# Order of the last column pieces at the kernel's tail: Vector's copy-out and gain steps against the PE's final accumulation into the token banks

A Trainium2 kernel in raw Bass, reviewed for correctness before it was run.

## The reference

~~~python
import math
import jax, jax.numpy as jnp
from jax import lax
import numpy as np
D_MODEL = 1024
BATCH = 1
SEQ = 256
DEPTH = 1
CHUNK = 64
CONV_WIDTH = 1024
CONV_K = 3
SSM_WIDTH = 512
SSM_GROUP = 16
SSM_GROUPS = SSM_WIDTH // SSM_GROUP
SSM_STATE = 64
DT_MIN = 1e-3
DT_MAX = 1e-1
N_BRANCHES = 2
IN_COLS = 3 * CONV_WIDTH + SSM_WIDTH + N_BRANCHES * D_MODEL
N_EXPERT_GROUPS = 4
EXPERTS_PER_GROUP = 8
N_EXPERTS = N_EXPERT_GROUPS * EXPERTS_PER_GROUP
EXPERT_FF = 512
TOP_K_INNER = 2
EPS = 1e-6
kernel_name = "hybrid_conv_s5_hiermoe_block"
def rms_norm(x, g):
    xf = x.astype(jnp.float32)
    y = xf * lax.rsqrt(jnp.mean(xf * xf, axis=-1, keepdims=True) + EPS)
    return (y * g.astype(jnp.float32)).astype(x.dtype)
def short_conv_branch(xc, bg, cg, conv_w, conv_b, w_out):
    v = cg * xc
    y = lax.conv_general_dilated(
        v, conv_w.astype(v.dtype), window_strides=(1,), padding=[(CONV_K - 1, 0)],
        dimension_numbers=("NWC", "WIO", "NWC"), feature_group_count=CONV_WIDTH)
    y = y + conv_b
    return (bg * y) @ w_out
def _ssm_combine(e1, e2):
    a1, s1 = e1
    a2, s2 = e2
    return a1 * a2, a2 * s1 + s2
def s5_branch(u, a_re, a_im, log_dt, b_re, b_im, c_re, c_im, d_skip, w_glu_a, w_glu_b):
    bsz, length, _ = u.shape
    f32 = jnp.float32
    uf = u.astype(f32).reshape(bsz, length, SSM_GROUPS, SSM_GROUP)
    lam = lax.complex(a_re.astype(f32), a_im.astype(f32))
    dt = jnp.exp(log_dt.astype(f32))[:, None]
    a_bar = jnp.exp(lam * dt)
    b = lax.complex(b_re.astype(f32), b_im.astype(f32))
    b_bar = ((a_bar - 1.0) / lam)[..., None] * b
    bu = lax.complex(jnp.einsum("gnh,blgh->blgn", b_bar.real, uf),
                     jnp.einsum("gnh,blgh->blgn", b_bar.imag, uf))
    a_seq = jnp.broadcast_to(a_bar[None, None], bu.shape)
    _, states = lax.associative_scan(_ssm_combine, (a_seq, bu), axis=1)
    y = (jnp.einsum("ghn,blgn->blgh", c_re.astype(f32), states.real)
         - jnp.einsum("ghn,blgn->blgh", c_im.astype(f32), states.imag))
    y = y.reshape(bsz, length, SSM_WIDTH) + d_skip.astype(f32) * u.astype(f32)
    y = jax.nn.gelu(y).astype(u.dtype)
    return (y @ w_glu_a) * jax.nn.sigmoid(y @ w_glu_b)
def hier_moe(h, w_route_group, b_route_group, w_route_expert, b_route_expert,
             w_gate, w_up, w_down):
    bsz, length, d = h.shape
    t = bsz * length
    hf = h.reshape(t, d)
    f32 = jnp.float32
    pg = jax.nn.softmax((hf @ w_route_group + b_route_group).astype(f32), axis=-1)
    pg_top, g_idx = lax.top_k(pg, 1)
    le = (hf @ w_route_expert + b_route_expert).astype(f32).reshape(t, N_EXPERT_GROUPS, EXPERTS_PER_GROUP)
    le_sel = jnp.take_along_axis(le, g_idx[:, :, None], axis=1)[:, 0]
    pe = jax.nn.softmax(le_sel, axis=-1)
    pe_top, e_idx = lax.top_k(pe, TOP_K_INNER)
    pe_top = pe_top / jnp.sum(pe_top, axis=-1, keepdims=True)
    weights = pg_top * pe_top
    expert_ids = g_idx * EXPERTS_PER_GROUP + e_idx
    combine = jnp.sum(jax.nn.one_hot(expert_ids, N_EXPERTS, dtype=f32) * weights[..., None], axis=1)
    out = jnp.zeros((t, d), f32)
    for e in range(N_EXPERTS):
        a = jax.nn.silu(hf @ w_gate[e]) * (hf @ w_up[e])
        out = out + combine[:, e:e + 1] * (a @ w_down[e]).astype(f32)
    return out.astype(h.dtype).reshape(bsz, length, d)
def setup_inputs(seed: int = 0) -> dict:
    key = jax.random.key(seed)
    ks = jax.random.split(key, 24)
    f32 = jnp.float32
    nrm = lambda k, shape, scale: jax.random.normal(k, shape, f32) * scale
    L_, D = DEPTH, D_MODEL
    G, N, H = SSM_GROUPS, SSM_STATE, SSM_GROUP
    return {
        "x": nrm(ks[0], (BATCH, SEQ, D), 1.0),
        "norm_mix": 1.0 + nrm(ks[1], (L_, D), 0.01),
        "w_in": nrm(ks[2], (L_, D, IN_COLS), D ** -0.5),
        "conv_w": nrm(ks[3], (L_, CONV_K, 1, CONV_WIDTH), CONV_K ** -0.5),
        "conv_b": nrm(ks[4], (L_, CONV_WIDTH), 0.01),
        "w_conv_out": nrm(ks[5], (L_, CONV_WIDTH, D), CONV_WIDTH ** -0.5),
        "ssm_a_re": -0.5 + nrm(ks[6], (L_, G, N), 0.01),
        "ssm_a_im": jnp.pi * jnp.arange(N, dtype=f32)[None, None, :] + nrm(ks[7], (L_, G, N), 0.01),
        "ssm_log_dt": jax.random.uniform(ks[8], (L_, G), f32, math.log(DT_MIN), math.log(DT_MAX)),
        "ssm_b_re": nrm(ks[9], (L_, G, N, H), (2 * H) ** -0.5),
        "ssm_b_im": nrm(ks[10], (L_, G, N, H), (2 * H) ** -0.5),
        "ssm_c_re": nrm(ks[11], (L_, G, H, N), (2 * N) ** -0.5),
        "ssm_c_im": nrm(ks[12], (L_, G, H, N), (2 * N) ** -0.5),
        "ssm_d": nrm(ks[13], (L_, SSM_WIDTH), 1.0),
        "w_glu_a": nrm(ks[14], (L_, SSM_WIDTH, D), SSM_WIDTH ** -0.5),
        "w_glu_b": nrm(ks[15], (L_, SSM_WIDTH, D), SSM_WIDTH ** -0.5),
        "gate_bias": nrm(ks[16], (L_, N_BRANCHES, D), 0.01),
        "w_o": nrm(ks[17], (L_, D, D), D ** -0.5),
        "norm_ffn": 1.0 + nrm(ks[18], (L_, D), 0.01),
        "w_route_group": nrm(ks[19], (L_, D, N_EXPERT_GROUPS), D ** -0.5),
        "b_route_group": nrm(ks[20], (L_, N_EXPERT_GROUPS), 0.01),
        "w_route_expert": nrm(ks[21], (L_, D, N_EXPERTS), D ** -0.5),
        "b_route_expert": nrm(ks[22], (L_, N_EXPERTS), 0.01),
        "w_gate": nrm(jax.random.fold_in(ks[23], 0), (L_, N_EXPERTS, D, EXPERT_FF), D ** -0.5),
        "w_up": nrm(jax.random.fold_in(ks[23], 1), (L_, N_EXPERTS, D, EXPERT_FF), D ** -0.5),
        "w_down": nrm(jax.random.fold_in(ks[23], 2), (L_, N_EXPERTS, EXPERT_FF, D), EXPERT_FF ** -0.5),
        "norm_final": 1.0 + nrm(jax.random.fold_in(ks[23], 3), (D,), 0.01),
    }
def reference(x, norm_mix, w_in, conv_w, conv_b, w_conv_out, ssm_a_re, ssm_a_im, ssm_log_dt,
              ssm_b_re, ssm_b_im, ssm_c_re, ssm_c_im, ssm_d, w_glu_a, w_glu_b, gate_bias, w_o,
              norm_ffn, w_route_group, b_route_group, w_route_expert, b_route_expert,
              w_gate, w_up, w_down, norm_final):
    bsz, length, d = x.shape
    c0, c1, c2, c3 = CONV_WIDTH, 2 * CONV_WIDTH, 3 * CONV_WIDTH, 3 * CONV_WIDTH + SSM_WIDTH
    for l in range(DEPTH):
        h = rms_norm(x, norm_mix[l])
        p = h @ w_in[l]
        xc, bg, cg, u, gl = p[..., :c0], p[..., c0:c1], p[..., c1:c2], p[..., c2:c3], p[..., c3:]
        gates = jax.nn.sigmoid(gl.reshape(bsz, length, N_BRANCHES, d) + gate_bias[l])
        ya = short_conv_branch(xc, bg, cg, conv_w[l], conv_b[l], w_conv_out[l])
        yb = s5_branch(u, ssm_a_re[l], ssm_a_im[l], ssm_log_dt[l], ssm_b_re[l], ssm_b_im[l],
                       ssm_c_re[l], ssm_c_im[l], ssm_d[l], w_glu_a[l], w_glu_b[l])
        mixed = gates[..., 0, :] * ya + gates[..., 1, :] * yb
        x = x + mixed @ w_o[l]
        h2 = rms_norm(x, norm_ffn[l])
        x = x + hier_moe(h2, w_route_group[l], b_route_group[l], w_route_expert[l],
                         b_route_expert[l], w_gate[l], w_up[l], w_down[l])
    return rms_norm(x, norm_final)
_drawn_inputs = setup_inputs
def setup_inputs(seed=0):
    import zlib
    import numpy as np
    out = dict(_drawn_inputs(seed))
    spreads = {}
    factors = {'conv_b': 3.541,
     'ssm_a_re': 64.0,
     'ssm_log_dt': 16.452,
     'ssm_b_re': 25.32,
     'ssm_b_im': 17.075,
     'ssm_c_im': 12.059,
     'gate_bias': 8.0,
     'norm_ffn': 2.712,
     'b_route_group': 3.612,
     'b_route_expert': 8.0,
     'norm_final': 34.49,
     'ssm_a_im': 4.196,
     'ssm_c_re': 8.0}
    for name, (base, spread) in spreads.items():
        noise = np.random.default_rng([zlib.crc32(name.encode()), seed]).standard_normal(out[name].shape)
        drawn = base * np.exp(spread * noise) if base else spread * noise
        out[name] = __import__('jax').numpy.asarray(drawn.astype(out[name].dtype))
    for name, factor in factors.items():
        out[name] = (out[name] * factor).astype(out[name].dtype)
    return out
~~~

## The kernel before

This version passed the check below.

Parts that the change does not touch are left out, as marked.

~~~python
from contextlib import ExitStack
import concourse.bass as bass
from concourse import mybir
D = 1024
T = 256
P = 128
KD = D // P
TB = T // P
SSM = 512
YB = SSM // P
GROUPS, STATE, GH = 32, 64, 16
ST = GROUPS * STATE // P
NEG, EG, NE = 4, 8, 32
FF = 512
KF = FF // P
EPS = 1e-6
UNIT = 4096
RING = 8
MIX_RING = 7
NEIGHBOURS = (RING, RING + 1, 3, 4, 5, 6, RING + 3, 0, 1, 2, MIX_RING, RING + 2)
MIX_UNITS = 17
U_PIECES = 4
U_BANKS = (4, 5, 6, 7)
SLOTS = 32
PACK = P // SLOTS
PACKS = NE // PACK
PACK_UNITS = 12
ROUNDS = T // SLOTS
OVER_AT = 2
HEAD = 5
HEAD_PIECES = 6
LAST_COLUMNS = ((2, 0, 512), (3, 512, 256), (1, 768, 128), (0, 896, 128))
LAST_PART = len(LAST_COLUMNS) - 1
LAST_DOWN = ((0, 0, 2), (0, 2, KF), (1, 0, KF), (2, 0, KF), (3, 0, KF - 1), (3, KF - 1, KF))
# ... lines 35 to 41 left out
UNITS = expert_units_in_order()
TRANSFERS = [(v, 1) for v in range(PACK_UNITS + 4)]
# ... lines 44 to 46 left out
UNSELECTED = 1.0e4
TWO_PI = 6.283185307179586
PI_HI, PI_MID = 6.28125, 0.0019350051879882812
PI_LO = TWO_PI - PI_HI - PI_MID
ROUNDER = 12582912.0
PI_CLAMP = 3.1415925
EULER = 2.718281828459045
MASKED = -1.0e30
R_GMIX, R_ARE, R_AIM, R_LOGDT, R_CONVW, R_CONVB, R_GATEB, R_SSMD, R_GFFN, N_COLS = \
    0, 8, 24, 40, 56, 80, 88, 104, 108, 116
N_LOGITS = NEG + NE
STATES_KEPT = 6
GATE_LAG = 2
# ... lines 60 to 82 left out
def block_kernel(nc, x_in, x_columns, columns, mix, s5_b, s5_c, norm_ffn, route_w, route_b, first, middle, last_slices, last_left, last_third, last_fourth, last_most, last_least,
# ... lines 84 to 87 left out
    ALU = mybir.AluOpType
    ACT = mybir.ActivationFunctionType
    AX = mybir.AxisListType
    SCHEDULE = mixer_schedule()
    ctx = ExitStack()
    with ctx:
        def sb(name, shape, dt=f32):
            return ctx.enter_context(nc.sbuf_tensor(name, shape, dt))
        def sem(name):
            return ctx.enter_context(nc.semaphore(name))
# ... lines 98 to 194 left out
        BT = s5_region(0, YB, 2, P)
        CT = s5_region(1024, 2, YB, P)
# ... lines 197 to 203 left out
        bank = [ctx.enter_context(nc.psum_tensor(f"bank{i}", [P, 512], f32)) for i in range(8)]
# ... lines 205 to 308 left out
        moe_psum = sem("moe_psum")
        fg_ready = sem("fg_ready")
        left_ready = sem("left_ready")
        out_act = sem("out_act")
        out_dve = sem("out_dve")
        stored = sem("stored")
        SLOT_ORDER = [RING, RING + 1] + [u % MIX_RING for u in range(MIX_UNITS - MIX_RING, MIX_UNITS - 2)] + \
# ... lines 316 to 319 left out
        LEFT, RIGHT, TOKENS = (len(SLOT_ORDER) - i for i in (3, 2, 1))
        HALF = UNIT // 2
        FURTHER = {LEFT: 1, RIGHT: 2, TOKENS: 3, PACK_UNITS: 1, PACK_UNITS + 1: 1}
# ... lines 323 to 338 left out
        U_U, U_PARTS, U_CO, U_GLU, U_WO = 0, {"x": 1, "b": 2, "c": 3, "ga": 4, "gb": 5}, 11, (13, 14), (15, 16)
        def glu_half(u):
            return mix_slot(u).rearrange("p (i k n) -> p i k n", i=2, k=4)
        PIECES = ((0, 0, 512, 4), (0, 512, 512, 5), (1, 0, 512, 6), (1, 512, 384, 7), (1, 896, 128, 0))
        TURNED_BANKS, LOGIT_BANKS, RANK_BANKS = (0, 1, 2, 3, 2), (3, 1), (3, 1)
        KEPT = 3
        LAST = len(PIECES) - 1
# ... lines 346 to 352 left out
        ACT_BANK, Y_BANK, CO_BANKS = 0, 3, (0, 2, 1)
# ... lines 354 to 367 left out
        GATHER_PARTS, GATHER_BANKS = ((0,), (1, 2, 3), (4, 5, 6, 7)), (0, 2, 3)
# ... lines 369 to 625 left out
        def _(act):
# ... lines 627 to 760 left out
            for b in range(TB):
                act.wait_ge(rstd, 3 + b)
                act.wait_ge(fg_ready, b + 1)
                nc.scalar.activation(o_sb[:, b, 0:512], o_sb[:, b, 0:512], ACT.Copy, scale=stat[:, 4 + b:5 + b]).then_inc(out_act, 1)
        @block.vector
        def _(dve):
# ... lines 767 to 771 left out
            V = nc.vector
# ... lines 773 to 985 left out
            def keep_rank(b):
                V.tensor_tensor(rank[:, b, :], not_member[:, b], bank[RANK_BANKS[b]][:, 0:NE], ALU.add).then_inc(rank_ready, 1)
            def first_block_selected():
                dve.wait_ge(member_ready, 1)
                unselected(0)
                dve.wait_ge(rank_psum, 1)
                keep_rank(0)
                dve.wait_ge(slots_moved, 1)
                dve.wait_ge(rank_ready, 1)
                shape = [P, PACK, SLOTS]
                V.tensor_tensor(sel[:, 0], slot_no[:].unsqueeze(1).to_broadcast(shape),
                                rank[:, 0, first_experts].unsqueeze(2).to_broadcast(shape), ALU.is_equal).then_inc(first_sel, 1)
            def second_block_selected():
                shape = [P, PACK, SLOTS]
                dve.wait_ge(member_ready, TB)
                link(V.scalar_tensor_tensor(wsel[:, 1], member[:, 1, first_experts].unsqueeze(2).to_broadcast(shape), UNSELECTED,
                                            slot_low[:].unsqueeze(1).to_broadcast(shape), ALU.mult, ALU.add))
                dve.wait_ge(rank_psum, 2)
                V.tensor_tensor(sel[:, 1], wsel[:, 1], bank[RANK_BANKS[1]][:, first_experts].unsqueeze(2).to_broadcast(shape),
                                ALU.is_equal).then_inc(sel_ready[0], 1)
            dve.wait_ge(route_in, 32)
            add_piece(0)
            first_share(0, 0)
            add_piece(1)
            add_share(1, 2, 0, 1, meansq)
            route(0)
            add_piece(2)
            first_share(2, 1)
            first_block_selected()
            add_piece(3)
            add_share(3, 1, 1, 2, left_ready)
            add_piece(LAST)
            add_share(LAST, 3, 1, 3, meansq)
            route(1)
            second_block_selected()
            def per_token(ap, n):
                return ap.unsqueeze(2).to_broadcast([P, TB, n])
            unselected(1)
            keep_rank(1)
            def second_choices():
                V.tensor_tensor(second_hot, from_end[:].unsqueeze(1).to_broadcast([P, TB, NE]), per_token(rs[:, 2, :], NE), ALU.is_equal).then_inc(hot_ready, 1)
            def sum_of_groups():
                dve.wait_ge(exp_ready, 1)
                V.tensor_reduce(rs[:, 11, :], group_exp, AX.X, ALU.add).then_inc(group_sum, 1)
            def count_most():
                link(V.tensor_reduce(cnt_f[:], bank[RANK_BANKS[1]][:, NE:2 * NE], AX.X, ALU.max))
                V.tensor_copy(most[:], cnt_f[:]).then_inc(most_ready, 1)
            def exponents():
                V.tensor_tensor(group_shifted, lg[:, :, 0:NEG], per_token(rs[:, 0, :], NEG), ALU.subtract).then_inc(expin_ready, 1)
                V.tensor_tensor(rs[:, 8, :], top[:, :, 1], top[:, :, 0], ALU.subtract).then_inc(expin_ready, 1)
            def expert_pack(o, done, number, rank_of, weight_of, weighted=None, whole=True):
                shape = [P, TB, PACK, SLOTS]
                if weighted is None:
                    V.tensor_tensor(sel, number.unsqueeze(1).unsqueeze(1).to_broadcast(shape),
                                    rank_of.unsqueeze(3).to_broadcast(shape), ALU.is_equal).then_inc(sel_ready[o], 1)
                else:
                    count_most()
                    exponents()
                    second_choices()
                    dve.wait_ge(gather_psum[o], done * 3)
                    V.tensor_copy(*gathered(2)).then_inc(xT_dve[o], 1)
                    sum_of_groups()
                    dve.wait_ge(weighted, 1)
                dve.wait_ge(sel_ready[o], done)
                V.tensor_tensor(wsel, sel, weight_of.unsqueeze(3).to_broadcast(shape), ALU.mult).then_inc(wsel_ready[o], 1)
                if weighted is None:
                    dve.wait_ge(gather_psum[o], done * 3)
                    V.tensor_copy(*gathered(2)).then_inc(xT_dve[o], 1)
                dve.wait_ge(silu_ready[o], done)
                dve.wait_ge(up_psum[o], done * 2)
                V.tensor_tensor(act_sb.rearrange("p c q -> p q c"),
                                silu.rearrange("p (q c) -> p q c", c=KF),
                                bank[1][:].rearrange("p (q c) -> p q c", c=KF), ALU.mult).then_inc(act_ready[o], 1)
                if whole:
                    dve.wait_ge(down_psum[o], done * 2)
                    V.tensor_copy(y_sb[:, 512:D], bank[3][:]).then_inc(y_dve[o], 1)
            def main_pack(pk):
                experts = slice(pk * PACK, (pk + 1) * PACK)
                if pk == 0:
                    dve.wait_ge(rank_ready, TB)
                expert_pack(0, pk + 1, slot_no[:], rank[:, :, experts], weight[:, :, experts],
                            weighted=weight_ready if pk == 0 else None, whole=pk < PACKS - 1)
            def over_experts():
                V.tensor_scalar(over_no, slot_no[:], float(SLOTS), None, ALU.add).then_inc(over_slots, 1)
                with dve.Fori(1, ROUNDS) as rnd:
                    with dve.If(most_r > rnd * SLOTS):
                        with dve.Fori(0, PACKS) as it:
                            dve.wait_ge(over_slots, rnd)
                            experts = bass.ds(it * PACK, PACK)
                            expert_pack(1, (rnd - 1) * PACKS + it + 1, over_no, rank[:, :, experts], weight[:, :, experts])
                        V.tensor_scalar(over_no, over_no, float(SLOTS), None, ALU.add).then_inc(over_slots, 1)
            for pk in range(OVER_AT):
                main_pack(pk)
            dve.wait_ge(most_ready, 1)
            most_r = dve.value_load(most[0:1, 0:1], min_val=0, max_val=T)
            with dve.If(most_r > SLOTS):
                over_experts()
            for pk in range(OVER_AT, PACKS):
                main_pack(pk)
            dve.wait_ge(fin_ready, 2)
            def keep_columns(part):
                from_bank, at, n = LAST_COLUMNS[part]
                dve.wait_ge(down_psum[0], 2 * PACKS - 1 + part)
                V.tensor_copy(y_sb[:, at:at + n], bank[from_bank][:, 0:n]).then_inc(y_dve[0], 1)
            def share(part, b):
                i = TB * part + b
                to = stat[:, b:b + 1] if part < LAST_PART else stat[:, 2 + b:3 + b]
                dve.wait_ge(sumsq, LAST + 1 + i + 1)
                if part:
                    dve.wait_ge(left_ready, 3 + TB * (part - 1) + b + 1)
                V.tensor_scalar(to, stat[:, 6 + i:7 + i], 1.0 / D, stat[:, b:b + 1] if part else EPS,
                                ALU.mult, ALU.add).then_inc(left_ready if part < LAST_PART else meansq, 1)
            def times_gain(part, b):
                _, at, n = LAST_COLUMNS[part]
                V.tensor_tensor(o_sb[:, b, at:at + n], bank[4 + 2 * b + at // 512][:, at % 512:at % 512 + n], g_fin[:, at:at + n],
                                ALU.mult).then_inc(fg_ready, 1)
            keep_columns(1)
            for part in range(2):
                for b in range(TB):
                    share(part, b)
                    times_gain(part, b)
            keep_columns(2)
            for b in range(TB):
                share(2, b)
                times_gain(2, b)
            keep_columns(LAST_PART)
            for b in range(TB):
                share(LAST_PART, b)
            dve.wait_ge(fg_ready, LAST_PART * TB)
            last_at = LAST_COLUMNS[LAST_PART][1]
            for b in range(TB):
                dve.wait_ge(rstd, 3 + b)
                V.tensor_scalar(o_sb[:, b, 512:last_at], o_sb[:, b, 512:last_at], stat[:, 4 + b:5 + b], None, ALU.mult)
                V.scalar_tensor_tensor(o_sb[:, b, last_at:D], bank[4 + 2 * b + 1][:, last_at - 512:512], stat[:, 4 + b:5 + b],
                                       g_fin[:, last_at:D], ALU.mult, ALU.mult).then_inc(out_dve, 1)
        @block.tensor
        def _(pe):
            pe.sem_inc(over_units, PACK_UNITS)
            MM = nc.tensor.matmul
            def keep_clock(to, n):
                for _ in range(n):
                    MM(bank[to][:, 0:P], ident[:], ident[:], start=True, stop=True)
            pe.wait_ge(consts, 1)
            keep_clock(1, 7)
            owed = [0]
            def project(dst, w, n, rhs, done, kn=KD, arrives=None):
                for k in range(kn):
                    if arrives is not None:
                        pe.wait_ge(arrives, k + 1)
                    ins = MM(dst, w[:, k, n * P:(n + 1) * P], rhs[:, k, :], start=k == 0, stop=k == kn - 1)
                    if k == 0 and owed[0]:
                        ins.then_inc(units_used, owed[0])
                        owed[0] = 0
                return ins.then_inc(done, 1)
            for k in range(KD):
                if k % 2 == 0:
                    pe.wait_ge(u_in[k // 2], 16)
                pe.wait_ge(h_raw_ready, k + 1)
                for n in range(YB):
                    ins = MM(bank[U_BANKS[n]][:, 0:T], w8(U_U)[:, k, n * P:(n + 1) * P], h_raw[:, k, :],
                             start=k == 0, stop=k == KD - 1)
                    if k == KD - 1:
                        ins.then_inc(u_psum, 1)
                if k == 3:
                    pe.wait_ge(square_step, 2 * U_PIECES)
                    MM(bank[1][:, 0:T], ones[:], square_sum[:, 0:T], start=True, stop=True).then_inc(square_psum, 1)
            owed[0] += 1
            def main(what, n):
                if what == "co":
                    if n == 0:
                        pe.wait_ge(ga_ready, KD)
                    if n == 2:
                        pe.wait_ge(gb_ready, KD)
                    if n >= 3:
                        pe.wait_ge(ya_ready, n - 2)
                    mix_loaded(pe, U_CO + n // 4)
                    project(bank[co_bank(n)][:, 0:T], w8(U_CO + n // 4), n % 4, z_sb, ya_psum, arrives=z_ready if n == 0 else None)
                    if n % 4 == 3:
                        owed[0] += 1
                    return
                unit = U_PARTS[what] + 5 * (n // 4)
                if what == "x":
                    if 1 <= n <= GATE_LAG:
                        pe.wait_ge(xs_ready, n)
                    elif n == GATE_LAG + 1:
                        pe.wait_ge(ga_ready, 1)
                    elif n > GATE_LAG:
                        pe.wait_ge(gb_ready, n - GATE_LAG)
                    dst, done = bank[ACT_BANK][:, 0:T], xbc_psum
                elif what == "b":
                    if n >= 2:
                        pe.wait_ge(z_ready, n - 1)
                    dst, done = bank[conv_bank(n)][:, 0:T], xbc_psum
                elif what == "c":
                    dst, done = bank[conv_bank(n)][:, T:2 * T], xbc_psum
                elif what == "ga":
                    if n + GATE_LAG < KD:
                        pe.wait_ge(xs_ready, n + GATE_LAG + 1)
                    elif n + GATE_LAG == KD:
                        pe.wait_ge(gb_ready, n)
                    else:
                        pe.wait_ge(ga_ready, n)
                    dst, done = bank[gate_bank(what, n)][:, 0:T], ga_psum
                else:
                    if n + GATE_LAG < KD:
                        pe.wait_ge(ga_ready, n + 1)
                    elif n + GATE_LAG == KD:
                        pe.wait_ge(z_ready, KD - 1)
                    else:
                        pe.wait_ge(gb_ready, n)
                    dst, done = bank[gate_bank(what, n)][:, 0:T], gb_psum
                mix_loaded(pe, unit)
                project(dst, w8(unit), n % 4, hT, done, arrives=hT_ready if (what, n) == ("x", 0) else None)
                if n % 4 == 3:
                    owed[0] += 1
            def row_tile(q):
                return slice(32 * q, 32 * q + 32)
            def scan_in(b):
                if b == 0:
                    pe.wait_ge(b_in, 16)
                    pe.wait_ge(u_ready, YB)
                else:
                    pe.wait_ge(bu_used, 4 * b)
                for i in range(2):
                    for q in range(4):
                        ins = MM(bank[4 + q][:, i * T:(i + 1) * T], BT[row_tile(q), b, i, :], uT[row_tile(q), b, :],
                                 start=True, stop=True)
                ins.then_inc(bu_psum, 4)
            def scan_out(b):
                if b == 0:
                    pe.wait_ge(ct_ready, 1)
                    pe.wait_ge(gb_ready, 1)
                else:
                    pe.wait_ge(ypre_ready, b)
                pe.wait_ge(s_ready, 4 * b + 4)
                for i in range(2):
                    for q in range(4):
                        ins = MM(bank[Y_BANK][row_tile(q), 0:T], CT[:, i, b, row_tile(q)], state(4 * b + q)[:, i, :],
                                 start=i == 0, stop=i == 1)
                ins.then_inc(q_used, 4)
            for what, n in SCHEDULE:
                if what == "bu":
                    scan_in(n)
                elif what == "out":
                    scan_out(n)
                elif what not in ("step", "ypre", "gelu"):
                    main(what, n)
            def project_out(i, ks):
                b, c0, n, to = PIECES[i]
                unit = U_WO[c0 // 512]
                mix_loaded(pe, unit)
# ... lines 1237 to 1385 left out
            def whole_down(o, done, of_expert):
                for h in range(2):
                    for c in range(KF):
                        for e in range(PACK):
                            ins = MM(bank[2 + h][quarter(e), :], actT[:, c, quarter(e)],
                                     of_expert[e][:, D * c + 512 * h:D * c + 512 * h + 512], start=c == 0, stop=c == KF - 1)
                    ins.then_inc(down_psum[o], 1)
            def rest_of_tokens(o, done):
                gather(o, (3, 4, 5, 6, 7))
                pe.wait_ge(wselT_ready[o], done)
            def whole_pack(o, done, units, loaded_of, gate_row=None):
                tokens_in(o, done)
                rest_of_tokens(o, done)
                pe.wait_ge(xT_act[o], done * 2)
                pe.wait_ge(xT_dve[o], done)
                for i in range(2):
                    whole_gate_up(o, done, i, loaded_of(i), gate_row if i == 0 else None)
                    pe.wait_ge(up_psum[o], done * 2 - 1 + i)
                    pe.sem_inc(units, PACK)
                turn_act(o, done)
                whole_down(o, done, loaded_of(2))
                pe.wait_ge(down_psum[o], done * 2)
                pe.sem_inc(units, PACK)
                combine(o, done)
            def first_pack():
                pe.wait_ge(sel_ready[0], 1)
                first_gather((0, 1), 1)
                pe.wait_ge(xT_act[0], 1)
                for k in range(KD):
                    if k == 1:
                        first_gather(range(2, 6), 1)
                        pe.wait_ge(xT_act[0], 2)
                    if k == 2:
                        first_gather(range(6, KD), 1)
                    if k == 4:
                        pe.wait_ge(xT_dve[0], 1)
                    if k == 6:
                        turn_weights(0, 1, 2)
                    wt = slots[expert_loaded(k)][0].rearrange("p (i e n) -> p i e n", i=2, e=PACK)
                    for i in range(2):
                        if k == 0 and i == 1:
                            pe.wait_ge(most_ready, 1)
                        for e in range(PACK):
                            ins = MM(bank[i][quarter(e), :], xT[:, k, quarter(e)], wt[:, 1 - i, e, :], start=k == 0, stop=k == KD - 1)
                        if i == 0 and k < 2:
                            ins.then_inc(gate_half, 1)
                        if k == KD - 1:
                            ins.then_inc(up_psum[0], 1)
                    if k < KD - 1:
                        ins.then_inc(expert_units, 1)
                pe.wait_ge(up_psum[0], 2)
                pe.sem_inc(expert_units, 1)
                turn_act(0, 1)
                for c in range(KF):
                    wt = expert_view(expert_loaded(8 + c), D)
                    down_rows(0, c, wt)
                    if c < KF - 1:
                        keep_clock(0, 9)
                pe.wait_ge(down_psum[0], 2)
                pe.sem_inc(expert_units, 1)
                pe.wait_ge(wselT_ready[0], 1)
                pe.wait_ge(x2_kept, KEPT)
                combine(0, 1)
            def down_rows(o, c, wt):
                for h in range(2):
                    for e in range(PACK):
                        ins = MM(bank[2 + h][quarter(e), :], actT[:, c, quarter(e)], wt[:, e, 512 * h:512 * h + 512],
                                 start=c == 0, stop=c == KF - 1)
                    if c == KF - 1:
                        ins.then_inc(down_psum[o], 1)
                if c < KF - 1:
                    ins.then_inc(expert_units, 1)
            def add_to_tokens(part):
                _, at, n = LAST_COLUMNS[part]
                for b in range(TB):
                    MM(bank[4 + 2 * b + at // 512][:, at % 512:at % 512 + n], wselT[:, b, :], y_sb[:, at:at + n],
                       start=False, stop=True, skip_group_check=True).then_inc(moe_psum, 1)
            def last_gate_up():
                first = units_before(PACKS - 1)
                tokens_in(0, PACKS)
                rest_of_tokens(0, PACKS)
                pe.wait_ge(xT_act[0], PACKS * 2)
                pe.wait_ge(xT_dve[0], PACKS)
                for w in range(8):
                    wt = expert_view(expert_loaded(first + w), 1024)
                    for kk in range(2):
                        k = 2 * (w // 2) + kk
                        for e in range(PACK):
                            ins = MM(bank[w % 2][quarter(e), :], xT[:, k, quarter(e)], wt[:, e, FF * kk:FF * kk + FF],
                                     start=k == 0, stop=k == KD - 1)
                    if w < 6:
                        ins.then_inc(expert_units, 1)
                    else:
                        ins.then_inc(up_psum[0], 1)
                        pe.wait_ge(up_psum[0], 2 * PACKS - 7 + w)
                        pe.sem_inc(expert_units, 1)
                    if w in (5, 6):
                        keep_clock(3, 8)
                keep_clock(3, 4)
                turn_act(0, PACKS)
            def last_down():
                first = units_before(PACKS - 1, ("pair",))
                for i, (part, c0, c1) in enumerate(LAST_DOWN):
                    to, _, n = LAST_COLUMNS[part]
                    slot = slots[expert_loaded(first + i)][0]
                    wt = slot[:, 0:(c1 - c0) * PACK * n].rearrange("p (c e n) -> p c e n", e=PACK, n=n)
                    for c in range(c0, c1):
                        for e in range(PACK):
                            ins = MM(bank[to][quarter(e), 0:n], actT[:, c, quarter(e)], wt[:, c - c0, e, :],
                                     start=c == 0, stop=c == KF - 1)
                    if c1 == KF:
                        ins.then_inc(down_psum[0], 1)
                    if i == 0:
                        keep_clock(3, 8)
                    if i == 1:
                        pe.wait_ge(y_act[0], PACKS)
                        add_to_tokens(0)
                    if i == 2:
                        pe.wait_ge(y_dve[0], PACKS)
                        add_to_tokens(1)
                    if i == 3:
                        pe.wait_ge(y_dve[0], PACKS + 1)
                        pe.wait_ge(fg_ready, 2 * TB)
                        add_to_tokens(2)
                pe.wait_ge(y_dve[0], PACKS + 2)
                pe.wait_ge(fg_ready, LAST_PART * TB)
                add_to_tokens(LAST_PART)
            def loaded_in_turn(pk):
                def of(i):
                    found = []
                    for v in range(units_before(OVER_AT) + PACK * i, units_before(OVER_AT) + PACK * i + PACK):
                        if transfer_of(v)[0] == v:
                            pe.wait_ge(slots[slot_of(v)][1], pk * 16 + 16 * (landings(slot_of(v), v) - OVER_AT))
                        found.append(slots[slot_of(v)][0])
                    return found
                return of
            def second_loaded(i):
                first = units_before(OVER_AT - 1) + PACK * i
                return [slots[expert_loaded(first + e)][0] for e in range(PACK)]
            def over_experts():
                with pe.Fori(1, ROUNDS) as rnd:
                    with pe.If(most_r > rnd * SLOTS):
                        with pe.Fori(0, PACKS) as it:
                            done = (rnd - 1) * PACKS + it + 1
                            def of(i):
                                pe.wait_ge((over_gate, over_up, over_down)[i], done * (16 * PACK))
                                return [slots[(i * PACK + e) % (2 * PACK)][0] for e in range(PACK)]
                            whole_pack(1, done, over_units, of)
            def spread_gain():
                pe.wait_ge(fin_in, 16)
                pe.wait_ge(unit_row_ready, 1)
                for h in range(2):
                    MM(bank[h][:], unit_row, g_fin[0:1, 512 * h:512 * h + 512], start=True, stop=True).then_inc(fin_psum, 1)
                pe.wait_ge(fin_ready, 2)
            pe.wait_ge(h2_ready, TB)
            first_pack()
            pe.wait_ge(head_in, 16 * HEAD_PIECES)
            whole_pack(0, OVER_AT, expert_units, second_loaded, second_gate_row)
            spread_gain()
            pe.wait_ge(most_ready, 1)
            most_r = pe.value_load(most[0:1, 0:1], min_val=0, max_val=T)
            with pe.If(most_r > SLOTS):
                over_experts()
                pe.sem_inc(over_done, 1)
            with pe.Fori(OVER_AT, PACKS - 1) as pk:
                whole_pack(0, pk + 1, expert_units, loaded_in_turn(pk))
            last_gate_up()
            last_down()
def in_tiles(w, tiles, columns):
    return w.reshape(tiles, P, columns).transpose(1, 0, 2).reshape(P, tiles * columns)
def laid_out(inputs):
    import numpy as np
    one = {name: np.asarray(a)[0] if name not in ("norm_final",) else np.asarray(a) for name, a in inputs.items()}
    def column(vector):
        return vector.reshape(-1, P).T
    log_dt = np.repeat(one["ssm_log_dt"].reshape(ST, 2).T, STATE, axis=0)
    columns = np.concatenate([column(one["norm_mix"]), column(one["ssm_a_re"]), column(one["ssm_a_im"]), log_dt,
                              column(one["conv_w"]), column(one["conv_b"]), column(one["gate_bias"]),
                              column(one["ssm_d"]), column(one["norm_ffn"])], axis=1)
    def in_part(c0):
        return in_tiles(one["w_in"][:, c0:c0 + 512], KD, 512)
    def conv_out(h):
        return in_tiles(one["w_conv_out"][:, 512 * h:512 * h + 512], KD, 512)
    def glu(h):
        return np.concatenate([in_tiles(one[w][:, 512 * h:512 * h + 512], YB, 512) for w in ("w_glu_b", "w_glu_a")], axis=1)
    def out_columns(h):
        return in_tiles(one["w_o"][:, 512 * h:512 * h + 512], KD, 512)
    def by_quarters(half):
        return half.reshape(P, 2, 4, 4, P).transpose(0, 1, 3, 2, 4).reshape(P, UNIT)
    parts = [0, D, 2 * D, 3 * D + SSM, 3 * D + SSM + D]
    mix = np.stack([in_part(3 * D)] + [in_part(c0 + 512 * half) for half in range(2) for c0 in parts]
                   + [conv_out(0), conv_out(1), glu(0), glu(1), out_columns(0), by_quarters(out_columns(1))])
    s5_b = np.zeros((4, 2, GH, YB, 2, 2, STATE), np.float32)
    s5_c = np.zeros((2, STATE, 2, ST, 2, GH), np.float32)
    for i, part in enumerate(("re", "im")):
        b_of = one["ssm_b_" + part].reshape(YB, 4, 2, STATE, GH)
        c_of = one["ssm_c_" + part].reshape(ST, 2, GH, STATE)
        for g in range(2):
            s5_b[:, g, :, :, i, g, :] = b_of[:, :, g].transpose(1, 3, 0, 2)
            s5_c[g, :, i, :, g, :] = c_of[:, g].transpose(2, 0, 1)
    route_w = np.concatenate([one["w_route_group"], one["w_route_expert"]], axis=1)
    route_b = np.tile(np.concatenate([one["b_route_group"], one["b_route_expert"]]), (P, 1))
    def pack_of(name, pk, parts_of):
        w = one[name][pk * PACK:(pk + 1) * PACK]
        return w.reshape(PACK, P, parts_of, -1).transpose(2, 1, 0, 3)
    pairs = np.stack([pack_of("w_up", 0, KD), pack_of("w_gate", 0, KD)], axis=2).reshape(KD, P, UNIT)
    first = np.concatenate([pairs, pack_of("w_down", 0, KF).reshape(KF, P, UNIT)])
    whole = np.stack([one["w_" + what].reshape(PACKS, PACK, P, UNIT) for what in ("gate", "up", "down")], axis=1)
    middle = whole[1:PACKS - 1].transpose(0, 1, 3, 2, 4).reshape(PACKS - 2, 3, P, PACK * UNIT)
    slices = np.stack([pack_of("w_gate", PACKS - 1, 4), pack_of("w_up", PACKS - 1, 4)], axis=1).reshape(2, 4, P, UNIT)
    last_slices = slices.transpose(0, 2, 1, 3).reshape(2, P, 4 * UNIT)
    last = pack_of("w_down", PACKS - 1, KF)
    left, third, fourth, fifth = last[..., :512], last[..., 512:768], last[..., 768:896], last[..., 896:]
    def in_rows(piece):
        return piece.transpose(1, 0, 2, 3).reshape(P, -1)
    x_columns = one["x"].reshape(T, U_PIECES, 2, P).transpose(1, 3, 2, 0).reshape(U_PIECES, P, 2 * T)
    return {"x": inputs["x"], "x_columns": x_columns, "columns": columns, "mix": mix, "s5_b": s5_b.reshape(P, -1), "s5_c": s5_c.reshape(P, -1),
            "norm_ffn": inputs["norm_ffn"], "route_w": in_tiles(route_w, KD, N_LOGITS), "route_b": route_b, "first": first,
            "middle": middle, "last_slices": last_slices, "last_left": np.stack([in_rows(left[:2]), in_rows(left[2:])]), "last_third": in_rows(third),
            "last_fourth": in_rows(fourth), "last_most": in_rows(fifth[:KF - 1]), "last_least": in_rows(fifth[KF - 1:]),
            "w_gate": inputs["w_gate"], "w_up": inputs["w_up"], "w_down": inputs["w_down"],
            "norm_final": inputs["norm_final"]}
def kernel(**inputs):
    import numpy as np
    import concourse.bacc as bacc
    from concourse.bass_utils import run_bass_kernel_spmd
    nc = bacc.Bacc("TRN2", target_bir_lowering=False, num_devices=1, dynamic_dma_scratch_size=1024)
    arrays, args = {}, []
    for name, laid in laid_out(inputs).items():
        a = np.ascontiguousarray(laid)
        arrays[f"in_{name}"] = a
        args.append(nc.dram_tensor(f"in_{name}", a.shape, mybir.dt.from_np(a.dtype), kind="ExternalInput").ap())
    args.append(nc.dram_tensor("out_dram", (1, T, D), mybir.dt.float32, kind="ExternalOutput").ap())
    block_kernel(nc, *args)
    r = run_bass_kernel_spmd(nc, [arrays], core_ids=[0])
    return r.results[0]["out_dram"]
~~~

## The change

The last 128 output columns sit on the critical path at the end of the kernel. Vector now copies the last down-projection piece into `y_sb` after finishing only block 0 of the previous piece, instead of after both blocks. The PE starts the final `add_to_tokens(LAST_PART)` as soon as that copy is signalled on `y_dve`, without also waiting for the gain products. Block 1's mean-square share and gain product for the third piece then overlap with the final matmuls.

~~~diff
--- before.py
+++ after.py
@@ -1107,9 +1107,10 @@
             keep_columns(2)
             for b in range(TB):
                 share(2, b)
                 times_gain(2, b)
-            keep_columns(LAST_PART)
+                if b == 0:
+                    keep_columns(LAST_PART)
             for b in range(TB):
                 share(LAST_PART, b)
             dve.wait_ge(fg_ready, LAST_PART * TB)
             last_at = LAST_COLUMNS[LAST_PART][1]
@@ -1507,9 +1508,8 @@
                         pe.wait_ge(y_dve[0], PACKS + 1)
                         pe.wait_ge(fg_ready, 2 * TB)
                         add_to_tokens(2)
                 pe.wait_ge(y_dve[0], PACKS + 2)
-                pe.wait_ge(fg_ready, LAST_PART * TB)
                 add_to_tokens(LAST_PART)
             def loaded_in_turn(pk):
                 def of(i):
                     found = []
~~~

## The check

The check is the build for the chip, then a run in the instruction-level simulator with its race detector on. The run must end, and the outputs must be finite and agree with the reference within bounds. The ways it can end:

A. it passes
B. a data race: two accesses to the same memory (SBUF, PSUM or DRAM) that nothing orders, a PSUM bank conflict among them
C. a semaphore race: a wait that different increments can meet, or an increment or clear that is not ordered with a wait and can change what the wait sees
D. deadlock or hang: instructions wait on each other for ever, whether the build finds the cycle, the simulator stops, or the run times out
E. NaN or inf turns up in an output or on the way
F. wrong values: finite, but they differ from the reference by more than the check allows
G. a read of memory that was never written or still holds another tile's data, or an access out of bounds
H. the build refuses the kernel: no space, an operand or instruction that the hardware rules do not allow, or a check of the builder such as low-precision accumulation
I. the chip stops the program with an error

## The review, before the run

**Banks and columns at the tail.** `add_to_tokens(part)` writes `bank[4 + 2 * b + at // 512][:, at % 512:at % 512 + n]`.
- Part 1 (at 512, n 256) uses banks 5 and 7, columns 0:256.
- Part 2 (at 768, n 128) uses banks 5 and 7, columns 256:384.
- Part 3 (at 896, n 128) uses banks 5 and 7, columns 384:512.

`times_gain(2, b)` reads bank 5 or 7, columns 256:384, on Vector. Parts 2 and 3 therefore share a bank on all four quadrants, though not bytes.

**What ordered them before.** The PE waited for `y_dve[0] >= PACKS + 2` and for `fg_ready >= LAST_PART * TB`, which is 6. The sixth increment is that of `times_gain(2, 1)`, the read of bank 7. Vector also passes the `sumsq` wait in `share(2, 1)` before that read, so the wait covered the producer of that sum as well.

**What orders them now.** Vector runs `share(2,0)`, `times_gain(2,0)`, `keep_columns(3)`, `share(2,1)`, `times_gain(2,1)`. The only remaining PE wait is `pe.wait_ge(y_dve[0], PACKS + 2)`, met by `keep_columns(3)`.
- Bank 5: `times_gain(2,0)` precedes that copy in Vector's queue, so it is covered if completion in queue order counts.
- Bank 7: `times_gain(2,1)` follows that copy. No PE wait depends on it, and no Vector wait before it depends on the part 3 matmuls. `share(2,1)` waits on `sumsq` 11 + 1 = LAST + 1 + 5 + 1, and on `left_ready`; both concern part 2. The second matmul of `add_to_tokens(3)` and this read are unordered.

**Can they meet in time?** After `y_dve` rises, the PE does one 128-column fp32 matmul into bank 5, then one into bank 7. Vector does one [128,1] operation and then a 128-column PSUM read of bank 7. Both take a few hundred nanoseconds from the same event, so overlap is likely. The new order forces this read behind the signal that releases the PE.

**Are disjoint columns enough?** The Trainium skill's PSUM page says that two engines in one bank and 32-partition quadrant collide whatever the columns, and that guarding must be by bank and quadrant. The kernel follows this elsewhere: `pe.wait_ge(fg_ready, 2 * TB)` before `add_to_tokens(2)` guards reads of columns 0:256 against writes of 256:384. `add_to_tokens(1)` has no such wait, because `times_gain(0, b)` reads banks 4 and 6. The removed wait was the same kind of guard.

**The sum-of-squares read of part 2, block 1.** Its code is left out. If it reads bank 7 directly, it loses its order too: only `share(2,1)` collected its `sumsq`, and that now comes after the release.

**Deadlock.** `keep_columns(3)` needs `down_psum[0]` at 2·PACKS + 2, given after the last down slice. Before that the PE's last needs from Vector are `y_dve` PACKS + 1 and `fg_ready` 4, both earlier on Vector. There is no cycle.

**Counts.** `y_dve` still rises through PACKS, PACKS + 1, PACKS + 2 in the same order from one engine. `fg_ready` still reaches 6, and Vector keeps its own `dve.wait_ge(fg_ready, LAST_PART * TB)` before rescaling `o_sb`. `left_ready` values are unchanged.

**SBUF.** `keep_columns(3)` writes `y_sb[:, 896:1024]`, while the part 2 matmuls read 768:896. These are disjoint. `o_sb` slices are unchanged.

**Numerics and build.** The operations, shapes and accumulation flags are the same. The part 3 matmuls use `start=False`, so they clear no written bits. Values would agree if the accesses did not collide.

**Least trust:** bank 7, `times_gain(2, 1)` against `add_to_tokens(LAST_PART)` with b = 1. The main way to a pass is a checker that compares only bytes and ignores the bank.

Chances: A 10%, B 85%, C 1%, D 1%, E 0.5%, F 1%, G 0.5%, H 0.5%, I 0.5%.

Forecast: B

## The result

The version failed with a data race.

~~~text
PsumBankConflict: PSUM bank conflict (core 0): PE WRITE(bank7) and the earlier DVE READ(bank7) both use PSUM bank 7, partitions 0-31, and nothing orders them: the earlier instruction is DVE instruction #440 and engine PE is only synchronized with DVE instructions through #438. Two engines may not access one 2048-byte PSUM bank within the same 32-partition quadrant at the same time, reads included and whether or not their bytes overlap (here partitions 0-127 on DVE and 0-127 on PE): the bank is one single-ported RAM per partition and the hardware does not arbitrate. On trn2 the NEFF runs to completion and NRT reports TRAINIUM_NC_ERROR_TYPE_PSUM_COLLISION (NRT_EXEC_COMPLETED_WITH_ERR, code 1004), a colliding read can return corrupted data and a colliding Activation or DVE write is mostly dropped; measured for every pairing of a PE write, an Activation read or write and a DVE read or write in one block, clean across quadrants and across banks. Order the two with a semaphore wait, or put them on different banks. (neuron-cc's scheduler fences such pairs, in a pass concourse does not run; Tile serializes the accesses to each PSUM bank.)
Prior Instruction I-1711 : DVE TensorTensor out=[dt.float32@h2_region_set+1792:[[2048, 128], [1, 128]]] in=[dt.float32@bank7_set+256:[[512, 128], [1, 128]], dt.float32@work_region_set+2816:[[4096, 128], [1, 128]]] op=AluOpType.mult  update:S[fg_ready]++1
Current Instruction I-3438 :  PE Matmult out=[dt.float32@bank7_set+384:[[512, 128], [1, 128]]] in=[dt.float32@work_region_set+896:[[4096, 128], [1, 128]], dt.float32@work_region_set+1664:[[4096, 128], [1, 128]]] start_tensor_calc=False stop_tensor_calc=True tile_size=(128, 128) tile_position=(0, 0)  update:S[moe_psum]++1
~~~

## The repair

A later version passed the same check. Against the failing version:

~~~diff
--- before.py
+++ after.py
@@ -1099,32 +1099,29 @@
                 _, at, n = LAST_COLUMNS[part]
                 V.tensor_tensor(o_sb[:, b, at:at + n], bank[4 + 2 * b + at // 512][:, at % 512:at % 512 + n], g_fin[:, at:at + n],
                                 ALU.mult).then_inc(fg_ready, 1)
             keep_columns(1)
             for part in range(2):
                 for b in range(TB):
                     share(part, b)
                     times_gain(part, b)
             keep_columns(2)
-            for b in range(TB):
-                share(2, b)
-                times_gain(2, b)
-                if b == 0:
-                    keep_columns(LAST_PART)
+            share(2, 0)
+            keep_columns(LAST_PART)
+            share(2, 1)
             for b in range(TB):
                 share(LAST_PART, b)
-            dve.wait_ge(fg_ready, LAST_PART * TB)
-            last_at = LAST_COLUMNS[LAST_PART][1]
+            dve.wait_ge(fg_ready, 2 * TB)
             for b in range(TB):
                 dve.wait_ge(rstd, 3 + b)
-                V.tensor_scalar(o_sb[:, b, 512:last_at], o_sb[:, b, 512:last_at], stat[:, 4 + b:5 + b], None, ALU.mult)
-                V.scalar_tensor_tensor(o_sb[:, b, last_at:D], bank[4 + 2 * b + 1][:, last_at - 512:512], stat[:, 4 + b:5 + b],
-                                       g_fin[:, last_at:D], ALU.mult, ALU.mult).then_inc(out_dve, 1)
+                V.tensor_scalar(o_sb[:, b, 512:768], o_sb[:, b, 512:768], stat[:, 4 + b:5 + b], None, ALU.mult)
+                V.scalar_tensor_tensor(o_sb[:, b, 768:D], bank[4 + 2 * b + 1][:, 256:512], stat[:, 4 + b:5 + b], g_fin[:, 768:D],
+                                       ALU.mult, ALU.mult).then_inc(out_dve, 1)
         @block.tensor
         def _(pe):
             pe.sem_inc(over_units, PACK_UNITS)
             MM = nc.tensor.matmul
             def keep_clock(to, n):
                 for _ in range(n):
                     MM(bank[to][:, 0:P], ident[:], ident[:], start=True, stop=True)
             pe.wait_ge(consts, 1)
             keep_clock(1, 7)
@@ -1450,21 +1447,23 @@
             def down_rows(o, c, wt):
                 for h in range(2):
                     for e in range(PACK):
                         ins = MM(bank[2 + h][quarter(e), :], actT[:, c, quarter(e)], wt[:, e, 512 * h:512 * h + 512],
                                  start=c == 0, stop=c == KF - 1)
                     if c == KF - 1:
                         ins.then_inc(down_psum[o], 1)
                 if c < KF - 1:
                     ins.then_inc(expert_units, 1)
-            def add_to_tokens(part):
+            def add_to_tokens(part, squares_done=None):
                 _, at, n = LAST_COLUMNS[part]
                 for b in range(TB):
+                    if squares_done is not None:
+                        pe.wait_ge(sumsq, squares_done + b + 1)
                     MM(bank[4 + 2 * b + at // 512][:, at % 512:at % 512 + n], wselT[:, b, :], y_sb[:, at:at + n],
                        start=False, stop=True, skip_group_check=True).then_inc(moe_psum, 1)
             def last_gate_up():
                 first = units_before(PACKS - 1)
                 tokens_in(0, PACKS)
                 rest_of_tokens(0, PACKS)
                 pe.wait_ge(xT_act[0], PACKS * 2)
                 pe.wait_ge(xT_dve[0], PACKS)
                 for w in range(8):
@@ -1503,19 +1502,19 @@
                         add_to_tokens(0)
                     if i == 2:
                         pe.wait_ge(y_dve[0], PACKS)
                         add_to_tokens(1)
                     if i == 3:
                         pe.wait_ge(y_dve[0], PACKS + 1)
                         pe.wait_ge(fg_ready, 2 * TB)
                         add_to_tokens(2)
                 pe.wait_ge(y_dve[0], PACKS + 2)
-                add_to_tokens(LAST_PART)
+                add_to_tokens(LAST_PART, LAST + 1 + TB * 2)
             def loaded_in_turn(pk):
                 def of(i):
                     found = []
                     for v in range(units_before(OVER_AT) + PACK * i, units_before(OVER_AT) + PACK * i + PACK):
                         if transfer_of(v)[0] == v:
                             pe.wait_ge(slots[slot_of(v)][1], pk * 16 + 16 * (landings(slot_of(v), v) - OVER_AT))
                         found.append(slots[slot_of(v)][0])
                     return found
                 return of
~~~

## Which parts matter

Each of these was run through the same check:

- only the part of the repair at lines 1108 to 1121 (from `for b in range(TB):`) of the failing version: failed with a data race ("PsumBankConflict: PSUM bank conflict (core 0): PE WRITE(bank7) and the earlier Activation READ(bank7) both use PSUM bank 7, partitions 0-31, and nothing orders them: the earlier instruction is Activation instruction #124 and engine PE is only synchronized with Activation instructions through #123. Two engines may not access one 2048-byte PSUM bank within the same 32-partition quadrant at the same time, reads included and whether or not their bytes overlap (here partitions 0-127 on Activation and 0-127 on PE): the bank is one single-ported RAM per partiti")
- only the part of the repair at lines 1459 to 1462 (from `def add_to_tokens(part):`) of the failing version: failed with a data race, as before
- the repair without its part at lines 1108 to 1121 (from `for b in range(TB):`) of the failing version: failed with a data race, as before
- the repair without its part at lines 1512 to 1512 (from `add_to_tokens(LAST_PART)`) of the failing version: failed with a data race ("PsumBankConflict: PSUM bank conflict (core 0): PE WRITE(bank7) and the earlier Activation READ(bank7) both use PSUM bank 7, partitions 0-31, and nothing orders them: the earlier instruction is Activation instruction #124 and engine PE is only synchronized with Activation instructions through #123. Two engines may not access one 2048-byte PSUM bank within the same 32-partition quadrant at the same time, reads included and whether or not their bytes overlap (here partitions 0-127 on Activation and 0-127 on PE): the bank is one single-ported RAM per partiti")

## Why

**The fault.** Two edits act together. On Vector, `keep_columns(LAST_PART)` moved under `if b == 0:`, ahead of `share(2, 1)` and `times_gain(2, 1)`. On the PE, `pe.wait_ge(fg_ready, LAST_PART * TB)` was removed, so only `pe.wait_ge(y_dve[0], PACKS + 2)` stands before `add_to_tokens(LAST_PART)`.

**How the message arises.** The copy in `keep_columns(LAST_PART)` raises `y_dve` and releases the PE.
- In Vector's queue, `times_gain(2, 1)` comes after that copy. It reads bank 4 + 2·1 + 768 // 512 = 7 from column 256, 128 wide. This is the printed `bank7_set+256`, with `update:S[fg_ready]++1`.
- The PE's matmul for part 3, b = 1 writes bank 7 from column 384. This is the printed `bank7_set+384`.

The columns differ, but the bank and the partitions are the same. The tool says the PE is synchronized with DVE only through #438, while the read is #440. This fits the copy as #438, the share as #439 and the gain product as #440. The removed wait for 6 on `fg_ready` was met by exactly that read.

**A second race lay behind the first.** Activation also reads bank 7; its code is left out. Vector collects the square sum of part 2, block 1 in `share(2, 1)`, at `sumsq` 4 + 1 + 5 + 1 = 11. The old PE wait on `fg_ready` covered that sum transitively, because `times_gain(2, 1)` followed this share. With only the Vector lines of the repair, the run stops on an Activation read of bank 7, #124, with the PE synchronized through #123.

**What the repair does.**
- The lines at 1108 to 1121 remove `times_gain(2, b)`. The gain for columns 768:896 moves into the final `scalar_tensor_tensor`, which now reads columns 256:512 of the bank after `dve.wait_ge(rstd, 3 + b)`. Vector's last-part shares, and their `sumsq` waits of 12 and 13, precede it. The repair without these lines failed with a data race, so the PE wait alone does not suffice.
- `pe.wait_ge(sumsq, squares_done + b + 1)` together with the call `add_to_tokens(LAST_PART, LAST + 1 + TB * 2)` waits for 10 and then 11. The second value is the one that orders Activation's bank 7 read before the PE write. Without the call the run reports #124 again. The new parameter without the call changes nothing, since its default is `None`, and that run failed as before.
- For b = 0, `share(2, 0)` already waits for `sumsq` 10 before the copy that raises `y_dve`, so the new PE wait there looks redundant (not run without it).
- `dve.wait_ge(fg_ready, 2 * TB)` follows from the count. Only four increments remain, so a wait for 6 would never be met (not run).
- Writing 768 in place of `last_at` goes with the wider final product and orders nothing.

This is a cure: the Vector read moves past the last PE write, and the Activation read gets a semaphore edge. Restoring only the `fg_ready` wait on the PE should also order both reads, at the price of the intended overlap (not run).

**Not settled.** Activation's instructions are left out, so naming #124 as the part 2, block 1 square sum is an inference from the bank and from the `sumsq` value that cures it. The full message of the run without lines 1108 to 1121 is not printed.

## On a chip

Yes, if the accesses meet in time. The Trainium skill's PSUM page says that a TensorE write and a VectorE or ScalarE read in one bank and quadrant raise `PSUM_COLLISION` even at disjoint columns, with status 1004, and that colliding reads mostly return wrong data, in fewer elements for a smaller footprint. No chip run of this kernel is shown, so how often the two overlap is not known.

## The review in hindsight

The review was right in letter, place and mechanism. The deciding step was putting `times_gain(2,1)` after the copy that meets the only remaining PE wait, then guarding by bank where the columns differ. It also noticed that the sum-of-squares read of part 2, block 1 would lose its order if it reads bank 7 directly, and the partial runs show an unordered Activation read of bank 7.

Two small slips did no harm. "`sumsq` 11 + 1 = LAST + 1 + 5 + 1" should read 11, since `LAST` is 4. The statement that both waits "concern part 2" is loose. `share(2, 1)` waits for `left_ready` 3 + 2 + 1 + 1 = 7, which Vector's own `share(1, 1)` raises. Neither wait depends on part 3, so the conclusion stood.

## What to carry to other kernels

When a wait is removed or a signal is moved earlier, list every access that the old wait covered, including those of a third engine that it covered only through another engine's earlier wait. For PSUM, compare by bank and 32-partition quadrant: accesses of two engines to disjoint columns of one bank and quadrant still conflict. Each run here named one conflict, so after fixing it check the other accesses to the same bank.
